# A change to a kernel

A Trainium2 kernel in Tile for eight cores. Each change is traced through the code before it is run; then its result is given, and at the end why.

## The inputs

From the reference program:

~~~python
D_MODEL = 1024
BATCH = 1
SEQ = 256
DEPTH = 2
GLA_HEADS = 4
GLA_DK = 128
GLA_DV = 128
GLA_LOWRANK = 16
GLA_GATE_NORM = 16.0
GLA_CHUNK = 64
MOBA_HEADS = 8
MOBA_HD = 64
MOBA_BLOCK = 256
MOBA_TOPK = 3
MOBA_QCHUNK = 64
ROPE_THETA = 10000.0
MLSTM_HEADS = 4
MLSTM_DQK = 64
MLSTM_DV = 128
MLSTM_CHUNK = 64
MLSTM_CONV = 4
D_FF = 4 * D_MODEL
N_BRANCH = 3
EPS = 1e-6
GLA_K = GLA_HEADS * GLA_DK
GLA_V = GLA_HEADS * GLA_DV
MOBA_W = MOBA_HEADS * MOBA_HD
MLSTM_QK = MLSTM_HEADS * MLSTM_DQK
MLSTM_V = MLSTM_HEADS * MLSTM_DV
IN_SPLITS = (GLA_K, GLA_K, GLA_V, GLA_V, GLA_LOWRANK,
             MOBA_W, MOBA_W, MOBA_W,
             MLSTM_QK, MLSTM_QK, MLSTM_V, MLSTM_V, MLSTM_HEADS, MLSTM_HEADS,
             N_BRANCH * D_MODEL)
D_IN = sum(IN_SPLITS)
kernel_name = "hybrid_gla_moba_mlstm_block"
_drawn_inputs = setup_float32
def setup_float32(seed: int = 0) -> dict:
    key = jax.random.key(0)
    ks = jax.random.split(key, 24)
    def nrm(k, shape, fan_in):
        return jax.random.normal(k, shape, jnp.float32) * (fan_in ** -0.5)
    def gain(k, shape):
        return 1.0 + 0.02 * jax.random.normal(k, shape, jnp.float32)
    f_bias = (jnp.linspace(3.0, 6.0, MLSTM_HEADS, dtype=jnp.float32)[None, :]
              + 0.1 * jax.random.normal(ks[10], (DEPTH, MLSTM_HEADS), jnp.float32))
    return {
        "x": jax.random.normal(ks[0], (BATCH, SEQ, D_MODEL), jnp.float32),
        "norm1_g": gain(ks[1], (DEPTH, D_MODEL)),
        "w_in": nrm(ks[2], (DEPTH, D_MODEL, D_IN), D_MODEL),
        "gla_a_up": nrm(ks[3], (DEPTH, GLA_LOWRANK, GLA_K), GLA_LOWRANK),
        "gla_a_b": 0.02 * jax.random.normal(ks[4], (DEPTH, GLA_K), jnp.float32),
        "gla_norm_g": gain(ks[5], (DEPTH, GLA_DV)),
        "moba_qn_g": gain(ks[6], (DEPTH, MOBA_HD)),
        "moba_kn_g": gain(ks[7], (DEPTH, MOBA_HD)),
        "mlstm_conv_w": nrm(ks[8], (DEPTH, MLSTM_CONV, 2 * MLSTM_QK), MLSTM_CONV),
        "mlstm_i_b": 0.1 * jax.random.normal(ks[9], (DEPTH, MLSTM_HEADS), jnp.float32),
        "mlstm_f_b": f_bias,
        "mlstm_norm_g": gain(ks[11], (DEPTH, MLSTM_DV)),
        "gate_b": 0.02 * jax.random.normal(ks[12], (DEPTH, N_BRANCH * D_MODEL), jnp.float32),
        "w_br_gla": nrm(ks[13], (DEPTH, GLA_V, D_MODEL), GLA_V),
        "w_br_moba": nrm(ks[14], (DEPTH, MOBA_W, D_MODEL), MOBA_W),
        "w_br_mlstm": nrm(ks[15], (DEPTH, MLSTM_V, D_MODEL), MLSTM_V),
        "w_out": nrm(ks[16], (DEPTH, D_MODEL, D_MODEL), D_MODEL),
        "norm2_g": gain(ks[17], (DEPTH, D_MODEL)),
        "w_ff1": nrm(ks[18], (DEPTH, D_MODEL, D_FF), D_MODEL),
        "w_ff2": nrm(ks[19], (DEPTH, D_FF, D_MODEL), D_FF),
    }
def setup_float32(seed=0):
    import zlib
    import numpy as np
    out = dict(_drawn_inputs(seed))
    spreads = {}
    factors = {'gla_a_b': 8.0,
     'gla_norm_g': 6.367,
     'moba_qn_g': 8.0,
     'moba_kn_g': 8.0,
     'mlstm_i_b': 8.0,
     'mlstm_norm_g': 7.184,
     'gate_b': 8.0}
    for name, (base, spread) in spreads.items():
        noise = np.random.default_rng([zlib.crc32(name.encode()), seed]).standard_normal(out[name].shape)
        drawn = base * np.exp(spread * noise) if base else spread * noise
        out[name] = __import__('jax').numpy.asarray(drawn.astype(out[name].dtype))
    for name, factor in factors.items():
        out[name] = (out[name] * factor).astype(out[name].dtype)
    return out
def setup_inputs():
    return {k: jnp.asarray(v).astype(jnp.bfloat16) for k, v in setup_float32(0).items()}
~~~

## The kernel

This version passes the check below. Parts that the changes do not touch are left out, as marked.

~~~python
import math
import numpy as np
import ml_dtypes
from concourse import bass, mybir
BF = mybir.dt.bfloat16
F32 = mybir.dt.float32
F32R = mybir.dt.float32r
AF = mybir.ActivationFunctionType
OP = mybir.AluOpType
AX = mybir.AxisListType
GR = [list(range(8))]
C8 = ("core_a", "core_b", "hbm")
# ... lines 13 to 24 left out
def _core_constants():
    cst = np.zeros((8, 128, 20), np.float32)
    t1 = np.zeros((8, 24, 129), np.float32)
    for c in range(8):
# ... lines 29 to 34 left out
        rows = np.zeros(128)
# ... lines 36 to 76 left out
def kernel(tc, ins, outs):
# ... lines 78 to 96 left out
    ):
        def ps(name, dt=F32):
            return pp.tile([128, 512 if dt == F32 else 1024], dt, tag="bank", name=name)
        def wt(shape, dt, name):
            return wp.tile(shape, dt, name=name)
        def at(shape, dt, name):
            return ap.tile(shape, dt, name=name)
        W = [dict() for _ in range(2)]
        w_in = ins["w_in"]
        def win(l, c0, n):
            return w_in[l][:, bass.ds(c0, n)].rearrange("(k p) n -> p k n", p=128)
        for l in range(2):
            w = W[l]
            w["low"] = wt([128, 8, 24], BF, f"wlow{l}")
            w["aup"] = wt([16, 128], BF, f"aup{l}")
            w["tok"] = wt([128, 8, 322], BF, f"wtok{l}")
            w["vg"] = wt([128, 8, 256], BF, f"wvg{l}")
# ... lines 114 to 116 left out
            w["bg"] = wt([128, 4, 128], BF, f"wbg{l}")
            w["bl"] = wt([128, 4, 128], BF, f"wbl{l}")
            w["bm"] = wt([128, 4, 128], BF, f"wbm{l}")
# ... lines 120 to 131 stand in the diff
            out = []
            if part == 0:
                out.append(eng.dma_start(out=w["tok"][:, :, 0:64], in_=win(l, pid * 64 + 2064, 64)))
                out.append(eng.dma_start(out=w["tok"][:, :, 64:128], in_=win(l, pid * 64 + 2576, 64)))
                out.append(eng.dma_start(out=w["tok"][:, :, 128:192], in_=win(l, pid * 64 + 3088, 64)))
            if part == 1:
                out.append(eng.dma_start(out=w["k"][:], in_=win(l, offk, 128)))
                out.append(eng.dma_start(out=w["q"][:], in_=win(l, offq, 128)))
            if part == 2:
                out.append(eng.dma_start(out=w["vg"][:, :, 0:128], in_=win(l, offv, 128)))
                out.append(eng.dma_start(out=w["vg"][:, :, 128:256], in_=win(l, offg, 128)))
            return out
        def load_gate(l, eng):
            w = W[l]
            return [eng.dma_start(out=w["gate"][:, :, br, :], in_=win(l, own + 5144 + br * 1024, 128)) for br in (0, 2, 1)]
        def load_mid(l, eng):
            w = W[l]
            return [
                eng.dma_start(out=w["bg"][:], in_=ins["w_br_gla"][l].rearrange("(k p) n -> p k n", p=128)),
                eng.dma_start(out=w["bl"][:], in_=ins["w_br_mlstm"][l].rearrange("(k p) n -> p k n", p=128)),
# ... lines 152 to 164 stand in the diff
        sy = nc.sync
        xtok = wt([128, 2, 1024], BF, "xtok")
        idb = wt([128, 128], BF, "idb")
# ... lines 168 to 177 stand in the diff
        half2 = (pid // 2) % 2
        offq = (1 - isM) * h4 * 128 + isM * (half2 * 128 + 3600)
        offk = (1 - isM) * (h4 * 128 + 512) + isM * (half2 * 128 + 3856)
        offv = h4 * 128 + isM * 3088 + 1024
        offg = h4 * 128 + isM * 3088 + 1536
        own = pid * 128
        g.dma_start(out=W[0]["aup"][:], in_=ins["gla_a_up"][0][:, bass.ds(h4 * 128, 128)])
        cst = wt([128, 152], F32, "cst")
        g.dma_start(out=cst[:], in_=d_cst[bass.ds(pid, 1), :, :].rearrange("a p f -> (a p) f"))
        t1 = cst[0:24, 20:149]
        sel = wt([6, 6, 128], BF, "sel")
        sy.dma_start(out=sel[:], in_=d_sel[:, :, :])
        load_front(0, sy, 0)
        rope = wt([128, 2, 3, 32], F32, "rope")
        sy.dma_start(out=rope[:].rearrange("p a b c -> p (a b c)"), in_=d_rope[:, :])
        rowa = wt([4, 128], BF, "rowa")
        v.memset(rowa[:], 0.0)
# ... lines 195 to 207 stand in the diff
        sy.dma_start(out=W[0]["q"][:], in_=win(0, offq, 128))
        load_front(0, sy, 2)
        cr = wt([13, 128], BF, "cr")
        def load_cr():
            g.dma_start(out=cr[0:2, :], in_=ins["norm2_g"][:, bass.ds(own, 128)])
            g.dma_start(out=cr[2:8, :], in_=ins["gate_b"].rearrange("l (br n) -> (l br) n", br=3)[:, bass.ds(own, 128)])
            g.dma_start(out=cr[8:10, :], in_=ins["gla_norm_g"][:, :])
            g.dma_start(out=cr[10:12, :], in_=ins["mlstm_norm_g"][:, :])
            g.dma_start(out=cr[12:13, :], in_=ins["norm1_g"][1:2, bass.ds(own, 128)])
        xown = wt([128, 2, 128], BF, "xown")
# ... lines 218 to 223 stand in the diff
        onesb = wt([128, 128], BF, "onesb")
        v.memset(onesb[:], 1.0)
# ... lines 226 to 229 left out
        rqk = wt([128, 2, 4, 64], F32R, "rqk")
        v.memset(rqk[:].bitcast(F32), 0.0)
        mhalf = wt([128, 4], F32, "mhalf")
        v.memset(mhalf[:], -0.5)
        qs = wt([128, 260], BF, "qs")
        ks = wt([128, 260], BF, "ks")
        v.memset(qs[:], 0.0)
# ... lines 237 to 243 left out
        wbank = pwm.tile([128, 256], F32, name="wbank")
        def warm(n):
# ... lines 246 to 262 stand in the diff
                for k in range(4):
                    pe.transpose(pt[0:24, k * 128:(k + 1) * 128], w["low"][:, z * 4 + k, :], idb[:])
                if z:
# ... lines 266 to 272 stand in the diff
                n = min(3, 8 - k0)
                pw = ps(f"pw{l}{k0}")
                for k in range(k0, k0 + n):
                    pe.matmul(pw[:, (k - k0) * 129:(k - k0 + 1) * 129], lhsT=lt[:, k * 128:(k + 1) * 128], rhs=gd[:], start=True, stop=True)
                dst = w["tok"][:, k0:k0 + n, 192:321]
                src = pw[:, 0:n * 129].rearrange("p (k e) -> p k e", e=129)
                if k0 == 3:
                    s.copy(dst, src)
                else:
                    v.tensor_copy(dst, src)
        xT = at([128, 2, 8, 128], BF, "xT")
# ... lines 284 to 289 stand in the diff
        rh = at([128, 2], F32, "rh")
        rg = at([128, 2], F32, "rg")
        erm = at([128, 2], F32, "erm")
        def rowscale():
            v.tensor_scalar(out=rm[:], in0=st[:], scalar1=1.0 / 1024, scalar2=EPS, op0=OP.mult, op1=OP.add)
            rpow = g.tensor_tensor(out=r[:], in0=rm[:], in1=mhalf[:, 0:2], op=OP.pow)
# ... lines 296 to 303 stand in the diff
                for b in range(2):
                    pe.transpose(pt[:, k * 256 + b * 128:k * 256 + b * 128 + 128], xtok[:, b, (hh * 2 + k) * 128:(hh * 2 + k + 1) * 128], idb[:])
            for k in range(2):
                kk = hh * 2 + k
                src = pt[:, k * 256:(k + 1) * 256].rearrange("p (b f) -> p b f", b=2)
                if k % 2:
# ... lines 310 to 315 stand in the diff
        v.tensor_copy(idf[:], idb[:])
        rows = {}
        def rows_a():
            bca = wt([128, 4, 128], F32, "bca")
            p = ps("pbca")
            for k in range(4):
                pe.matmul(p[:, k * 128:(k + 1) * 128], lhsT=sel[0:4, k, :], rhs=rowa[:], start=True, stop=True)
            s.copy(bca[:], p[:].rearrange("p (k f) -> p k f", k=4))
            rows["a"] = bca
        def rows_b():
            bcb = wt([128, 2, 128], F32, "bcb")
            p = ps("pbcb")
            for k in range(2):
                pe.matmul(p[:, k * 128:(k + 1) * 128], lhsT=sel[0:2, k, :], rhs=rowb[:], start=True, stop=True)
            s.activation(bcb[:, :, 0:64], p[:, 0:256].rearrange("p (k f) -> p k f", k=2)[:, :, 0:64], AF.Copy, scale=0.125)
            s.copy(bcb[:, :, 64:128], p[:, 0:256].rearrange("p (k f) -> p k f", k=2)[:, :, 64:128])
            rows["b"] = bcb
        def rows_conv():
            p = ps("pcb", BF)
            pe.transpose(p[:, 0:16], cb[:], idb[0:16, 0:16])
            c = wt([128, 16], F32, "colc")
            v.tensor_copy(c[:], p[:, 0:16])
            rows["conv"] = c
        def rows_r():
# ... lines 340 to 346 stand in the diff
            d, bca = cv[l], rows["a"]
            fi = wt([128, 1], F32, f"fi{l}")
            sc8 = wt([128, 8], F32, f"sc8{l}")
            yb = wt([128, 129], F32, f"yb{l}")
            v.tensor_tensor(out=sc8[:], in0=bca[:, 2 + l, 0:8], in1=cst[:, 9:17], op=OP.mult)
            v.tensor_reduce(out=yb[:, 128:129], in_=sc8[:, 0:4], axis=AX.X, op=OP.add)
            v.tensor_reduce(out=fi[:], in_=sc8[:, 4:8], axis=AX.X, op=OP.add)
            v.tensor_scalar(out=yb[:, 0:128], in0=bca[:, l, :], scalar1=cst[:, 17:18], scalar2=fi[:], op0=OP.mult, op1=OP.add)
            d["yb"] = yb
        def setup_conv(l, eng):
            d, col = cv[l], rows["conv"]
            cw = wt([128, 8], F32, f"cw{l}")
            eng.tensor_scalar(out=cw[:, 0:4], in0=col[:, l * 4:l * 4 + 4], scalar1=cst[:, 5:6], scalar2=None, op0=OP.mult)
            eng.tensor_scalar(out=cw[:, 4:8], in0=col[:, 8 + l * 4:12 + l * 4], scalar1=cst[:, 7:8], scalar2=None, op0=OP.mult)
            eng.tensor_tensor(out=cw[:, 3:4], in0=cw[:, 3:4], in1=cst[:, 6:7], op=OP.add)
            eng.tensor_tensor(out=cw[:, 7:8], in0=cw[:, 7:8], in1=cst[:, 8:9], op=OP.add)
            dg = wt([128, 8, 128], BF, f"dg{l}")
            d["dg"] = dg
            def build(ts, e):
                for t in ts:
                    if e is s:
                        s.activation(dg[:, t, :], idb[:], AF.Copy, scale=cw[:, t:t + 1])
                        continue
                    e.tensor_scalar(out=dg[:, t, :], in0=idb[:], scalar1=cw[:, t:t + 1], scalar2=None, op0=OP.mult)
            d["build"] = build
        def setup_rope(l):
            d = cv[l]
            TC = wt([128, 2, 2, 64], F32, f"TC{l}")
            TS = wt([128, 2, 2, 64], F32, f"TS{l}")
            gq = rows["b"][:, l, :].rearrange("p (w e) -> p w e", w=2)
            e = v if l == 0 else g
            e.tensor_tensor(
                out=TC[:].rearrange("p b w (h f) -> p b (w h) f", h=2),
                in0=rope[:, :, 0:1, :].to_broadcast([128, 2, 4, 32]),
                in1=rows["b"][:, l:l + 1, :].rearrange("p o (w f) -> p o w f", f=32).to_broadcast([128, 2, 4, 32]),
                op=OP.mult)
            for b in range(2):
                for h in range(2):
# ... lines 385 to 403 stand in the diff
        xres = at([128, 256], F32, "xres")
        def open_cc(outs_, sems, stream):
            cm = tc.collective(replica_groups=GR, shared_outs=outs_, sems=sems, stream=stream)
            return cm, cm.__enter__()
        def send(cc, z, dst, src, pattern="R p f -> S p R f", a2a=False, **kw):
            kw["rearrange" if a2a else "repeat"] = pattern
            return cc.remote_dma_broadcast_einops(dst, src, remote_sem=cc.sems[z], **kw)
        for l in range(2):
            w = W[l]
# ... lines 413 to 415 left out
            def row_mm(colt, name):
                p = ps(f"prb{name}{l}")
                for b in range(2):
                    pe.matmul(p[:, b * 128:(b + 1) * 128], lhsT=colt[:, b:b + 1].to_broadcast([128, 128]), rhs=idf[:], start=True, stop=True)
                o = at([128, 256], F32, f"row{name}")
                return o, p
            def proj(p, o, wk, k0=0, k1=8):
                for k in range(k0, k1):
                    pe.matmul(p[:, o:o + 256], lhsT=wk(k), rhs=xT[:, :, k, :], start=(k == 0), stop=(k == 7))
            rf = r[:].bitcast(F32)
            y = at([128, 2, 129], F32, "y")
            qkv = at([128, 2, 3, 64], F32, "qkv")
            mv = at([128, 2, 64], BF, "mv")
            sp = at([128, 2, 128], BF, "sp")
            sq = at([128, 64], F32, "sq")
            ss = at([128, 2, 2], F32, "ss")
            rn = at([128, 2, 2], F32, "rn")
            ro1 = at([128, 2, 2, 64], F32, "ro1")
            ro2 = at([128, 2, 2, 64], F32, "ro2")
            rk = at([128, 2, 64], F32, "rk")
            pQ = []
            pG = None
            if l == 0:
                rows_a()
# ... lines 440 to 445 stand in the diff
                    pe.matmul(p[:, 0:192], lhsT=xT[:, b, k, :], rhs=w["tok"][:, k, 0:192], start=(k == 0), stop=(k == 7))
                pQ.append(p)
# ... lines 448 to 455 stand in the diff
                        rows_conv()
# ... lines 457 to 496 stand in the diff
            pe.matmul(pM[:, 257:258], lhsT=tri[:, 0, :], rhs=sp[:, 1, 0:1], start=False, stop=True)
            pB = ps(f"pB{l}")
            pe.matmul(pB[:, 0:128], lhsT=sp[:, 0, :], rhs=tri[:, 1, :], start=True, stop=True)
# ... lines 500 to 531 stand in the diff
            s.activation(ek[:], pB[:, 0:256], AF.Exp, scale=cst[:, 1:2])
# ... lines 533 to 572 stand in the diff
            pe.matmul(pS[:, 128:256], lhsT=kd[:, 0:128], rhs=qx[:], start=True, stop=True)
            pmc = ps(f"pmc{l}")
            for b in range(2):
                pe.matmul(pmc[:, b:b + 1], lhsT=M[0:1, b * 128:(b + 1) * 128], rhs=onesf[0:1, 0:1], start=True, stop=True)
            pvproj(1)
# ... lines 578 to 637 left out
            pOm = ps(f"pOm{l}")
            pe.matmul(pOm[0:64, 0:128], lhsT=mv[:, 0, :], rhs=PT[:, 0:128], start=True, stop=True)
            pe.matmul(pOm[0:64, 128:256], lhsT=mv[:, 0, :], rhs=PT[:, 128:256], start=True, stop=False)
            pe.matmul(pOm[0:64, 128:256], lhsT=mv[:, 1, :], rhs=PT[:, 256:384], start=False, stop=True)
            s.copy(yM[:], pOm[0:64, 0:256])
            incm = send(ccY, 2, yMall[:], yM[:], "R (p k) f -> S (R p) k f", sizes={"k": 4})
# ... lines 644 to 646 left out
            for b in range(2):
                p = ps(f"pY{l}{b}", BF)
# ... lines 649 to 657 stand in the diff
                ccY.wait_inc(ccY.sems[b], inc, acquire=[yall[:, b]])
            cmY.__exit__(None, None, None)
# ... lines 660 to 664 left out
            if l == 0:
                po = ps("pown", BF)
                for b in range(2):
                    pe.transpose(po[:, b * 128:(b + 1) * 128], xown[:, b, :], idb[:])
# ... lines 669 to 675 left out
            for b in range(2):
                sl = slice(b * 128, (b + 1) * 128)
# ... lines 678 to 682 left out
            for b in range(2):
                p = ps(f"pgl{l}{b}")
# ... lines 685 to 687 left out
                pgl.append(p)
            mt2 = at([128, 256], F32, "mt2")
            for b in range(2):
                sl = slice(b * 128, (b + 1) * 128)
                v.scalar_tensor_tensor(out=mix[:, sl], in0=tg[:, 1, sl], scalar=1.0, in1=pbm[b][:, 0:128], op0=OP.add, op1=OP.mult)
            for b in range(2):
                sl = slice(b * 128, (b + 1) * 128)
                v.scalar_tensor_tensor(out=mt[:, sl], in0=tg[:, 0, sl], scalar=1.0, in1=pgl[b][:, 0:128], op0=OP.add, op1=OP.mult)
                v.scalar_tensor_tensor(out=mt2[:, sl], in0=tg[:, 2, sl], scalar=1.0, in1=pgl[b][:, 128:256], op0=OP.add, op1=OP.mult)
# ... lines 697 to 702 stand in the diff
            cmX.__exit__(None, None, None)
# ... lines 704 to 711 stand in the diff
            px = []
            for b in range(2):
                sl = slice(b * 128, (b + 1) * 128)
                p = ps(f"px{l}{b}")
                for k in range(8):
                    pe.matmul(p[:, 0:128], lhsT=w["out"][:, k, :], rhs=mixall[:, b, k, :], start=(k == 0), stop=(k == 7))
                px.append(p)
                evx = v.scalar_tensor_tensor(out=xg[:, sl], in0=p[:, 0:128], scalar=d["g2h"][:], in1=xrg[:, sl], op0=OP.mult, op1=OP.add)
                inc = send(ccZ, b, xall[:, b], xg[:, sl])
            warm(6)
            for b in range(2):
# ... lines 723 to 731 stand in the diff
                    pe.matmul(p[:, b:b + 1], lhsT=sqt[:, b * 128:(b + 1) * 128], rhs=onesb[:, 0:1], start=True, stop=True)
                so = at([128, 2], F32, f"so{name}")
                ev = v.tensor_copy(so[:], p[:, 0:2])
                return so, ev
            def stat_sum(sa, name):
                t = at([128, 2], F32, f"stt{name}")
                v.tensor_reduce(out=t[:], in_=sa[:].rearrange("p r c -> p c r"), axis=AX.X, op=OP.add)
# ... lines 739 to 747 stand in the diff
            cmZ.__exit__(None, None, None)
            rec = at([128, 2, 8, 128], BF, "rec")
            cmF, ccF = open_cc([rec[:, 0], rec[:, 1]], 2, "f")
            hT = at([128, 2, 4, 128], BF, "hT")
            rl = at([128, 2, 4, 128], F32, "rl")
# ... lines 753 to 761 stand in the diff
            for b in range(2):
                for z in range(2):
                    p = ps(f"pu{l}{b}{z}")
                    for m in (2 * z, 2 * z + 1):
                        for k in range(8):
                            pe.matmul(p[:, (m % 2) * 128:(m % 2) * 128 + 128], lhsT=w["f1"][:, k, m * 128:(m + 1) * 128], rhs=xall[:, b, k, :], start=(k == 0), stop=(k == 7))
                    s.activation(rl[:, b, 2 * z:2 * z + 2, :], p[:, 0:256].rearrange("p (m f) -> p m f", m=2), AF.Relu)
                    v.tensor_tensor(out=hT[:, b, 2 * z:2 * z + 2, :], in0=rl[:, b, 2 * z:2 * z + 2, :], in1=rl[:, b, 2 * z:2 * z + 2, :], op=OP.mult)
                if b == 0:
                    st2 = stat_sum(sab, "b")
                    v.tensor_scalar(out=rrm[:], in0=st2[:], scalar1=1.0 / 1024, scalar2=EPS, op0=OP.mult, op1=OP.add)
# ... lines 773 to 775 left out
            def ff2(b, z):
                p = ps(f"pf{l}{b}{z}")
                for m in (2 * z, 2 * z + 1):
                    for k in range(4):
                        pe.matmul(p[:, (m % 2) * 128:(m % 2) * 128 + 128], lhsT=w["f2"][:, k, m * 128:(m + 1) * 128], rhs=hT[:, b, k, :], start=(k == 0), stop=(k == 3))
                dst = part[:, b, 2 * z:2 * z + 2, :]
                src = p[:, 0:256].rearrange("p (m f) -> p m f", m=2)
                return s.copy(dst, src) if z % 2 else v.tensor_copy(dst, src)
            for z in range(4):
                evp = ff2(0, z)
            inc = send(ccF, 0, rec[:, 0], part[:, 0], "R p S f -> S p R f", True)
            if l == 0:
# ... lines 788 to 793 stand in the diff
                fold_b(1, *folded)
                rrrow, prr = row_mm(rr, "rr")
                s.copy(rrrow[:], prr[:, 0:256])
            for b in range(2):
                ccF.wait_inc(ccF.sems[b], inc, acquire=[rec[:, b]])
            cmF.__exit__(None, None, None)
            x3 = at([128, 256], F32, f"x3{l}")
            if l == 0:
                xTn = at([128, 2, 8, 128], BF, "xTn")
# ... lines 803 to 825 stand in the diff
                def pend1(ccT=ccT, saa=saa, sqa=sqa, stat_cols=stat_cols):
                    so, ev = stat_cols(sqa, "a")
                    incs = send(ccT, 2, saa[:], so[:])
                    after(load_front(1, sy, 2), ev)
                    return incs
                def pend2(incs, ccT=ccT, cmT=cmT, saa=saa, stat_sum=stat_sum):
                    ccT.wait_inc(ccT.sems[2], incs, acquire=[saa[:]])
                    cmT.__exit__(None, None, None)
                    return stat_sum(saa, "a")
                xT = xTn
                xres = x3
            else:
# ... lines 838 to 846 left out
                for b in range(2):
# ... lines 848 to 851 left out
                    inc = send(ccO, b, oall[:, b], xz[:, b, :])
                for b in range(2):
                    ccO.wait_inc(ccO.sems[b], inc, acquire=[oall[:, b]])
# ... lines 855 to 857 left out
~~~

## The check

Each version is built for the chip and then run in the instruction-level simulator with its race detector on. The run must end, and the outputs must be finite and agree with the reference within bounds. A version can fail by a data race, a semaphore race, a deadlock, NaN or inf, wrong values, a read of memory that it has not written, or a refusal by the build. The simulator fills memory that was never written with NaN and refuses most reads of bytes that still belong to an earlier tile. Tile gives a tile its slot at its first write; tiles of one tag take their slots in the order in which the code first writes them, while other ready work may be reordered; a deadlock over slots is found when the kernel is built.

## Change 1, to the kernel above

~~~diff
--- before.py
+++ after.py
@@ -120,12 +120,11 @@
             w["out"] = wt([128, 8, 128], BF, f"wout{l}")
             w["f1"] = wt([128, 8, 512], BF, f"wf1{l}")
             w["f2"] = wt([128, 4, 1024], BF, f"wf2{l}")
-        def load_small(l, eng, eng2):
+        def load_small(l, eng):
             w = W[l]
             return [
                 eng.dma_start(out=w["low"][:, :, 0:16], in_=win(l, 2048, 16)),
                 eng.dma_start(out=w["low"][:, :, 16:24], in_=win(l, 5136, 8)),
-                eng2.dma_start(out=w["aup"][:], in_=ins["gla_a_up"][l][:, bass.ds(h4 * 128, 128)]),
             ]
         def load_front(l, eng, part):
             w = W[l]
@@ -152,13 +151,12 @@
                 eng.dma_start(out=w["bm"][:], in_=ins["w_br_moba"][l].rearrange("(p k) n -> p k n", p=128)),
                 eng.dma_start(out=w["out"][:], in_=ins["w_out"][l].rearrange("(p k) n -> p k n", p=128)),
             ]
-        def load_ff(l, eng, z):
-            w = W[l]
-            if z < 2:
-                h = slice(z * 4, z * 4 + 4)
-                return [eng.dma_start(out=w["f1"][:, h], in_=ins["w_ff1"][l].rearrange("(k p) n -> p k n", p=128)[:, h])]
-            c = slice((z - 2) * 512, (z - 1) * 512)
-            return [eng.dma_start(out=w["f2"][:, :, c], in_=ins["w_ff2"][l].rearrange("(k p) n -> p k n", p=128)[:, :, c])]
+        def load_f1(l, eng, zs):
+            src = ins["w_ff1"][l].rearrange("(k p) n -> p k n", p=128)
+            return [eng.dma_start(out=W[l]["f1"][:, 2 * z:2 * z + 2], in_=src[:, 2 * z:2 * z + 2]) for z in zs]
+        def load_f2(l, eng):
+            src = ins["w_ff2"][l].rearrange("(k p) n -> p k n", p=128)
+            return [eng.dma_start(out=W[l]["f2"][:, :, c * 512:c * 512 + 512], in_=src[:, :, c * 512:c * 512 + 512]) for c in range(2)]
         def after(dmas, event):
             for dma in dmas:
                 tc.add_manual_dep(dma.ins, event.ins.name, SYNC, reason="paced prefetch")
@@ -168,10 +166,10 @@
         ca = wt([16, 128], BF, "ca")
         sy.dma_start(out=xtok[:, 0, :], in_=x[0][0:128, :])
         s.dma_start(out=idb[:], in_=d_idb[:, :])
-        s.dma_start(out=xtok[:, 1, :], in_=x[0][128:256, :])
-        sy.dma_start(out=W[0]["low"][:, :, 0:16], in_=win(0, 2048, 16))
+        sy.dma_start(out=xtok[:, 1, :], in_=x[0][128:256, :])
+        s.dma_start(out=ca[:], in_=ins["norm1_g"].rearrange("l (k p) -> (l k) p", p=128))
+        s.dma_start(out=W[0]["low"][:, :, 0:16], in_=win(0, 2048, 16))
         s.dma_start(out=W[0]["low"][:, :, 16:24], in_=win(0, 5136, 8))
-        s.dma_start(out=ca[:], in_=ins["norm1_g"].rearrange("l (k p) -> (l k) p", p=128))
         pid = nc.partition_id()
         isM = pid // 4
         h4 = pid % 4
@@ -195,13 +193,13 @@
         g.dma_start(out=rowa[0:2, :], in_=ins["gla_a_b"][:, bass.ds(h4 * 128, 128)])
         g.dma_start(out=rowa[2:4, 0:4], in_=ins["mlstm_i_b"][:, :])
         g.dma_start(out=rowa[2:4, 4:8], in_=ins["mlstm_f_b"][:, :])
-        rowb = wt([2, 128], BF, "rowb")
-        g.dma_start(out=rowb[0:2, 0:64], in_=ins["moba_qn_g"][:, :])
-        g.dma_start(out=rowb[0:2, 64:128], in_=ins["moba_kn_g"][:, :])
         cb = wt([16, 128], BF, "cb")
         conv = ins["mlstm_conv_w"].rearrange("l t c -> (l t) c")
         g.dma_start(out=cb[0:8, :], in_=conv[:, bass.ds(half2 * 128, 128)])
         g.dma_start(out=cb[8:16, :], in_=conv[:, bass.ds(half2 * 128 + 256, 128)])
+        rowb = wt([2, 128], BF, "rowb")
+        g.dma_start(out=rowb[0:2, 0:64], in_=ins["moba_qn_g"][:, :])
+        g.dma_start(out=rowb[0:2, 64:128], in_=ins["moba_kn_g"][:, :])
         pk = wt([128, 6, 128], BF, "pk")
         sy.dma_start(out=W[0]["k"][:], in_=win(0, offk, 128))
         sy.dma_start(out=pk[:], in_=d_pk[:, :, :])
@@ -218,6 +216,7 @@
         load_gate(0, sy)
         load_mid(0, sy)
         sy.dma_start(out=xown[:], in_=x[0][:, bass.ds(own, 128)].rearrange("(b p) d -> p b d", p=128))
+        sy.dma_start(out=W[1]["aup"][:], in_=ins["gla_a_up"][1][:, bass.ds(h4 * 128, 128)])
         tri = pk
         up = pk[:, 4, :]
         low = pk[:, 5, :]
@@ -246,17 +245,15 @@
             for _ in range(n):
                 pe.matmul(wbank[:], lhsT=onesb[:], rhs=zer[:], start=True, stop=True)
         table(AF.Softplus)
-        warm(14)
-        pca = ps("pca", BF)
-        pe.transpose(pca[:, 0:16], ca[:], idb[0:16, 0:16])
+        warm(8)
         g1c = wt([128, 16], F32, "g1c")
-        v.tensor_copy(g1c[:], pca[:, 0:16])
         idf = wt([128, 128], F32R, "idf")
+        gds = [wt([24, 129], BF, f"gd{l}") for l in range(2)]
+        def make_gd(l):
+            v.tensor_copy(gds[l][:], t1)
+            v.scalar_tensor_tensor(out=gds[l][0:16, 0:128], in0=W[l]["aup"][:], scalar=cst[0:16, 17:18], in1=t1[0:16, 0:128], op0=OP.mult, op1=OP.add)
         def fold_a(l):
             w = W[l]
-            gd = wt([24, 129], BF, f"gd{l}")
-            v.tensor_copy(gd[:], t1)
-            v.scalar_tensor_tensor(out=gd[0:16, 0:128], in0=w["aup"][:], scalar=cst[0:16, 17:18], in1=t1[0:16, 0:128], op0=OP.mult, op1=OP.add)
             lt = wt([24, 1024], BF, f"lt{l}")
             for z in range(2):
                 pt = ps(f"plow{l}{z}", BF)
@@ -266,7 +263,7 @@
                     s.copy(lt[:, z * 512:z * 512 + 512], pt[0:24, 0:512])
                 else:
                     v.tensor_copy(lt[:, 0:512], pt[0:24, 0:512])
-            return lt, gd
+            return lt, gds[l]
         def fold_b(l, lt, gd):
             w = W[l]
             for k0 in (0, 3, 6):
@@ -284,6 +281,9 @@
         st = at([128, 2], F32, "st")
         sqd = at([128, 2, 1024], BF, "sqd")
         s.activation(sqd[:, 0, :], xtok[:, 0, :], AF.Square, accum_out=st[:, 0:1])
+        pca = ps("pca", BF)
+        pe.transpose(pca[:, 0:16], ca[:], idb[0:16, 0:16])
+        s.copy(g1c[:], pca[:, 0:16])
         v.scalar_tensor_tensor(out=sqd[:, 1, :], in0=xtok[:, 1, :], scalar=1.0, in1=xtok[:, 1, :], op0=OP.mult, op1=OP.mult, accum_out=st[:, 1:2])
         rm = at([128, 2], F32, "rm")
         r = at([128, 2], F32R, "r")
@@ -296,8 +296,8 @@
             g.tensor_scalar(out=rh[:], in0=r[:].bitcast(F32), scalar1=0.5, scalar2=None, op0=OP.mult)
             g.tensor_scalar(out=rg[:], in0=r[:].bitcast(F32), scalar1=cst[:, 3:4], scalar2=None, op0=OP.mult)
             return rpow
+        load_cr()
         rowscale()
-        load_cr()
         for hh in range(4):
             pt = ps(f"pxt{hh}", BF)
             for k in range(2):
@@ -310,6 +310,7 @@
                     s.activation(xT[:, :, kk, :], src, AF.Copy, scale=g1c[:, kk:kk + 1])
                 else:
                     v.tensor_scalar(out=xT[:, :, kk, :], in0=src, scalar1=g1c[:, kk:kk + 1], scalar2=None, op0=OP.mult)
+        make_gd(0)
         lt0 = fold_a(0)
         warm(4)
         fold_b(0, *lt0)
@@ -340,7 +341,7 @@
             p = ps("pcr", BF)
             pe.transpose(p[:, 0:13], cr[:], idb[0:13, 0:13])
             c = wt([128, 13], F32, "colr")
-            v.tensor_copy(c[:], p[:, 0:13])
+            s.copy(c[:], p[:, 0:13])
             rows["r"] = c
         cv = [dict(), dict()]
         def setup_gate(l):
@@ -385,19 +386,19 @@
                     hs = slice(h * 32, h * 32 + 32)
                     e.tensor_tensor(out=TS[:, b, :, hs], in0=rope[:, b, 1 + h:2 + h, :].to_broadcast([128, 2, 32]), in1=gq[:, :, 32 - h * 32:64 - h * 32], op=OP.mult)
             d["TC"], d["TS"] = TC, TS
-        def setup_rest(l):
+        def setup_rest(l, e):
             d, col = cv[l], rows["r"]
             hb = wt([128, 3], F32, f"hb{l}")
-            v.tensor_scalar(out=hb[:], in0=col[:, 2 + 3 * l:5 + 3 * l], scalar1=0.5, scalar2=None, op0=OP.mult)
+            e.tensor_scalar(out=hb[:], in0=col[:, 2 + 3 * l:5 + 3 * l], scalar1=0.5, scalar2=None, op0=OP.mult)
             d["hb"] = hb
             g2h = wt([128, 1], F32, f"g2h{l}")
-            v.tensor_scalar(out=g2h[:], in0=col[:, l:1 + l], scalar1=0.5, scalar2=None, op0=OP.mult)
+            e.tensor_scalar(out=g2h[:], in0=col[:, l:1 + l], scalar1=0.5, scalar2=None, op0=OP.mult)
             d["g2h"] = g2h
             d["g2"] = col[:, l:1 + l]
             gn = wt([128, 2], F32, f"gn{l}")
-            v.tensor_scalar(out=gn[:, 0:1], in0=col[:, 8 + l:9 + l], scalar1=cst[:, 3:4], scalar2=0.5, op0=OP.mult, op1=OP.mult)
-            v.tensor_scalar(out=gn[:, 1:2], in0=col[:, 10 + l:11 + l], scalar1=cst[:, 4:5], scalar2=0.5, op0=OP.mult, op1=OP.mult)
-            v.tensor_tensor(out=gn[:, 0:1], in0=gn[:, 0:1], in1=gn[:, 1:2], op=OP.add)
+            e.tensor_scalar(out=gn[:, 0:1], in0=col[:, 8 + l:9 + l], scalar1=cst[:, 3:4], scalar2=0.5, op0=OP.mult, op1=OP.mult)
+            e.tensor_scalar(out=gn[:, 1:2], in0=col[:, 10 + l:11 + l], scalar1=cst[:, 4:5], scalar2=0.5, op0=OP.mult, op1=OP.mult)
+            e.tensor_tensor(out=gn[:, 0:1], in0=gn[:, 0:1], in1=gn[:, 1:2], op=OP.add)
             d["gn"] = gn[:, 0:1]
         for b in range(2):
             v.tensor_copy(va[:, b, 128:129], cst[:, 4:5])
@@ -440,6 +441,8 @@
                 rows_b()
                 setup_gate(0)
                 setup_rope(0)
+            else:
+                incs = pend1()
             for b in range(2):
                 p = ps(f"pQ{l}{b}")
                 for k in range(8):
@@ -448,8 +451,6 @@
                 s.copy(qkv[:, b].rearrange("p w e -> p (w e)"), p[:, 0:192])
                 for c in range(2):
                     s.activation(sq[:], p[:, c * 64:c * 64 + 64], AF.Square, scale=0.125, accum_out=ss[:, b, c:c + 1])
-                if l == 1 and b == 0:
-                    incs = pend1()
                 if b == 0:
                     pG = ps(f"pG{l}")
                     if l == 0:
@@ -457,40 +458,37 @@
                 for k in range(8):
                     pe.matmul(pG[:, b * 129:b * 129 + 129], lhsT=xT[:, b, k, :], rhs=w["tok"][:, k, 192:321], start=(k == 0), stop=(k == 7))
             TC, TS = d["TC"], d["TS"]
-            def rotate(b):
-                v.tensor_tensor(out=ro2[:, b, :, 0:32], in0=qkv[:, b, 0:2, 32:64], in1=TS[:, b, :, 0:32], op=OP.mult)
-                v.tensor_tensor(out=ro2[:, b, :, 32:64], in0=qkv[:, b, 0:2, 0:32], in1=TS[:, b, :, 32:64], op=OP.mult)
-                v.tensor_tensor(out=ro1[:, b], in0=qkv[:, b, 0:2, :], in1=TC[:, b], op=OP.mult)
-                v.tensor_tensor(out=rqk[:, b, 0, :], in0=ro1[:, b, 0, :], in1=ro2[:, b, 0, :], op=OP.add)
-                v.tensor_tensor(out=rk[:, b, :], in0=ro1[:, b, 1, :], in1=ro2[:, b, 1, :], op=OP.add)
-            rotate(0)
-            if l == 0:
-                setup_conv(0, v)
-                d["build"](range(4, 8), v)
+            def rotate(b, e):
+                e.tensor_tensor(out=ro2[:, b, :, 0:32], in0=qkv[:, b, 0:2, 32:64], in1=TS[:, b, :, 0:32], op=OP.mult)
+                e.tensor_tensor(out=ro2[:, b, :, 32:64], in0=qkv[:, b, 0:2, 0:32], in1=TS[:, b, :, 32:64], op=OP.mult)
+                e.tensor_tensor(out=ro1[:, b], in0=qkv[:, b, 0:2, :], in1=TC[:, b], op=OP.mult)
+                e.tensor_tensor(out=rqk[:, b, 0, :], in0=ro1[:, b, 0, :], in1=ro2[:, b, 0, :], op=OP.add)
+                e.tensor_tensor(out=rk[:, b, :], in0=ro1[:, b, 1, :], in1=ro2[:, b, 1, :], op=OP.add)
             if l == 1:
+                rotate(0, v)
                 st = pend2(incs)
                 rpow = rowscale()
-                after(load_gate(1, sy) + load_mid(1, sy), rpow)
+                after(load_gate(1, sy) + load_mid(1, sy) + load_f1(1, sy, range(2)), rpow)
+            else:
+                setup_conv(0, g)
+                d["build"](range(4, 8), s)
+                d["build"](range(4), g)
             cmY, ccY = open_cc([yall[:, 0], yall[:, 1], yMall[:]], 3, "y")
             for b in range(2):
                 v.scalar_tensor_tensor(out=y[:, b, :], in0=pG[:, b * 129:b * 129 + 129], scalar=rf[:, b:b + 1], in1=d["yb"][:], op0=OP.mult, op1=OP.add)
                 s.activation(sp[:, b, :], y[:, b, 0:128], AF.Softplus)
             table(AF.Exp)
             if l == 0:
-                d["build"](range(4), s)
+                rotate(0, v)
             v.tensor_scalar(out=erm[:], in0=rm[:], scalar1=EPS, scalar2=None, op0=OP.mult)
-            rotate(1)
-            v.tensor_tensor(out=ss[:], in0=ss[:], in1=erm[:].rearrange("p (b o) -> p b o", o=1).to_broadcast([128, 2, 2]), op=OP.add)
+            rotate(1, v if l == 0 else g)
+            (v if l == 0 else g).tensor_tensor(out=ss[:], in0=ss[:], in1=erm[:].rearrange("p (b o) -> p b o", o=1).to_broadcast([128, 2, 2]), op=OP.add)
             g.tensor_tensor(out=rn[:].rearrange("p b w -> p (b w)"), in0=ss[:].rearrange("p b w -> p (b w)"), in1=mhalf[:], op=OP.pow)
-            for b in range(2):
-                g.tensor_scalar(out=mv[:, b, :], in0=qkv[:, b, 2, :], scalar1=rf[:, b:b + 1], scalar2=None, op0=OP.mult)
+            rrow, prb = row_mm(r, "r")
+            v.tensor_copy(rrow[:], prb[:, 0:256])
             pk_ = ps(f"pk{l}")
             proj(pk_, 0, lambda k: w["k"][:, k, :])
-            rrow, prb = row_mm(r, "r")
-            v.tensor_copy(rrow[:], prb[:, 0:256])
             v.tensor_tensor(out=ks[:, 3:259], in0=pk_[:, 0:256], in1=rrow[:], op=OP.mult)
-            pq_ = ps(f"pq{l}")
-            proj(pq_, 0, lambda k: w["q"][:, k, :], 0, 4)
             pM = ps(f"pM{l}")
             pe.matmul(pM[:, 256:257], lhsT=tri[:, 0, :], rhs=sp[:, 0, 0:1], start=True, stop=True)
             pe.matmul(pM[:, 257:258], lhsT=onesb[:], rhs=sp[:, 0, 0:1], start=True, stop=False)
@@ -500,32 +498,33 @@
             pe.matmul(pB[:, 128:256], lhsT=sp[:, 1, :], rhs=tri[:, 2, :], start=True, stop=True)
             pe.matmul(pB[:, 258:259], lhsT=sp[:, 0, :], rhs=tri[:, 3, 0:1], start=True, stop=False)
             pe.matmul(pB[:, 258:259], lhsT=sp[:, 1, :], rhs=tri[:, 3, 1:2], start=False, stop=True)
-            proj(pq_, 0, lambda k: w["q"][:, k, :], 4, 8)
+            pq_ = ps(f"pq{l}")
+            proj(pq_, 0, lambda k: w["q"][:, k, :])
             u = at([128, 2], F32, "u")
             ur = at([128, 2], F32R, "ur")
             bpc = at([128, 2], F32, "bpc")
             v.tensor_scalar(out=bpc[:], in0=pM[:, 256:258], scalar1=cst[:, 4:5], scalar2=None, op0=OP.mult)
-            for b in range(2):
-                v.tensor_scalar(out=rqk[:, b, 2, :], in0=rk[:, b, :], scalar1=rn[:, b, 1:2], scalar2=None, op0=OP.mult)
             v.tensor_tensor(out=ur[:], in0=bpc[:], in1=y[:, :, 128], op=OP.add)
             v.tensor_tensor(out=u[:], in0=bpc[:], in1=y[:, :, 128], op=OP.add)
-            pT = [ps(f"pTq{l}"), ps(f"pTk{l}")]
-            for i in range(2):
-                for b in range(2):
-                    pe.matmul(pT[i][:, b * 128:b * 128 + 128], lhsT=rqk[:, b, 2 * i:2 * i + 2, :].rearrange("p a e -> p (a e)"), rhs=idf[:], start=True, stop=True)
             for b in range(2):
                 pe.matmul(pM[:, b * 128:(b + 1) * 128], lhsT=ur[:, b:b + 1].to_broadcast([128, 128]), rhs=idf[:], start=True, stop=True)
             v.tensor_tensor(out=qs[:, 3:259], in0=pq_[:, 0:256], in1=rrow[:], op=OP.mult)
-            qkT = at([64, 512], F32R, "qkT")
-            v.tensor_copy(qkT[:, 256:512], pT[1][0:64, 0:256])
             M = at([128, 256], F32, "M")
             v.tensor_tensor_scan(out=M[:], data0=pM[:, 0:256], data1=zer[:], initial=0.0, op0=OP.max, op1=OP.max)
+            for b in range(2):
+                v.tensor_scalar(out=rqk[:, b, 2, :], in0=rk[:, b, :], scalar1=rn[:, b, 1:2], scalar2=None, op0=OP.mult)
             pck = ps(f"pck{l}")
             for t in range(4):
                 pe.matmul(pck[:, 0:256], lhsT=d["dg"][:, 4 + t, :], rhs=ks[:, t:t + 256], start=(t == 0), stop=(t == 3))
+            pT = [ps(f"pTq{l}"), ps(f"pTk{l}")]
             pcq = ps(f"pcq{l}")
-            for t in range(4):
-                pe.matmul(pcq[:, 0:256], lhsT=d["dg"][:, t, :], rhs=qs[:, t:t + 256], start=(t == 0), stop=(t == 3))
+            for i in range(2):
+                for b in range(2):
+                    pe.matmul(pT[i][:, b * 128:b * 128 + 128], lhsT=rqk[:, b, 2 * i:2 * i + 2, :].rearrange("p a e -> p (a e)"), rhs=idf[:], start=True, stop=True)
+                if i == 0:
+                    for t in range(4):
+                        pe.matmul(pcq[:, 0:256], lhsT=d["dg"][:, t, :], rhs=qs[:, t:t + 256], start=(t == 0), stop=(t == 3))
+            qkT = at([64, 512], F32R, "qkT")
             ek = at([128, 256], F32, "ek")
             eq = at([128, 256], F32, "eq")
             ecc = at([128, 1], F32, "ecc")
@@ -533,40 +532,44 @@
             s.activation(eq[:], pB[:, 0:256], AF.Exp, scale=cst[:, 0:1], bias=cst[:, 2:3])
             s.activation(ecc[:], pB[:, 258:259], AF.Exp, scale=cst[:, 0:1])
             s.copy(qkT[:, 0:256], pT[0][0:64, 0:256])
+            kd = at([128, 256], BF, "kd")
+            v.tensor_tensor(out=kd[:], in0=pck[:, 0:256], in1=ek[:], op=OP.mult)
+            v.tensor_copy(qkT[:, 256:512], pT[1][0:64, 0:256])
+            pV = [ps(f"pV{l}{b}") for b in range(2)]
+            def pvproj(b, k0=0, k1=8):
+                for k in range(k0, k1):
+                    pe.matmul(pV[b][:, 0:256], lhsT=xT[:, b, k, :], rhs=w["vg"][:, k, :], start=(k == 0), stop=(k == 7))
+            if l == 1:
+                pvproj(0, 0, 4)
             pA2 = ps(f"pA2{l}")
             pe.matmul(pA2[:, 0:128], lhsT=idb[:], rhs=low, start=True, stop=False)
             pe.matmul(pA2[:, 0:128], lhsT=qkT[:, 0:128], rhs=qkT[:, 256:384], start=False, stop=True)
             pe.matmul(pA2[:, 128:256], lhsT=qkT[:, 128:256], rhs=qkT[:, 256:384], start=True, stop=True)
             pe.matmul(pA2[:, 256:384], lhsT=idb[:], rhs=low, start=True, stop=False)
             pe.matmul(pA2[:, 256:384], lhsT=qkT[:, 128:256], rhs=qkT[:, 384:512], start=False, stop=True)
+            if l == 0:
+                rows_r()
+            pvproj(0, 4 * l)
             DM = at([128, 2, 128], F32, "DM")
             for b in range(2):
                 g.tensor_tensor(out=DM[:, b, :], in0=M[:, b * 128:(b + 1) * 128], in1=up, op=OP.add)
+            for b in range(2):
+                g.tensor_scalar(out=mv[:, b, :], in0=qkv[:, b, 2, :], scalar1=rf[:, b:b + 1], scalar2=None, op0=OP.mult)
+            if l == 0:
+                setup_rest(0, g)
             D = at([128, 384], F32, "D")
             s.activation(D[:, 128:256], M[:, 128:256], AF.Exp, scale=-1.0, bias=u[:, 0:1])
             for b in range(2):
                 s.activation(D[:, b * 256:b * 256 + 128], DM[:, b, :], AF.Exp, scale=-1.0, bias=u[:, b:b + 1])
             qd = at([128, 256], BF, "qd")
-            kd = at([128, 256], BF, "kd")
             qx = at([128, 128], BF, "qx")
             nm = at([128, 2], F32, "nm")
             nmr = at([128, 2], F32, "nmr")
-            v.tensor_tensor(out=kd[:], in0=pck[:, 0:256], in1=ek[:], op=OP.mult)
             v.tensor_tensor(out=qd[:], in0=pcq[:, 0:256], in1=eq[:], op=OP.mult)
             v.tensor_scalar(out=qx[:], in0=qd[:, 128:256], scalar1=ecc[:], scalar2=None, op0=OP.mult)
             v.tensor_reduce(out=nm[:, 0:1], in_=pA2[:, 0:128], axis=AX.X, op=OP.max, negate=True)
             v.tensor_reduce(out=nm[:, 1:2], in_=pA2[:, 128:384], axis=AX.X, op=OP.max, negate=True)
             v.tensor_tensor(out=nmr[:], in0=nm[:], in1=rn[:, :, 0], op=OP.mult)
-            pV = []
-            def pvproj(b):
-                p = ps(f"pV{l}{b}")
-                for k in range(8):
-                    pe.matmul(p[:, 0:256], lhsT=xT[:, b, k, :], rhs=w["vg"][:, k, :], start=(k == 0), stop=(k == 7))
-                pV.append(p)
-            if l == 0:
-                rows_r()
-                setup_rest(0)
-            pvproj(0)
             pS = ps(f"pS{l}")
             pe.matmul(pS[:, 0:128], lhsT=kd[:, 0:128], rhs=qd[:, 0:128], start=True, stop=True)
             pe.matmul(pS[:, 256:384], lhsT=kd[:, 128:256], rhs=qd[:, 128:256], start=True, stop=True)
@@ -649,9 +652,7 @@
                 pe.transpose(p[:, 0:128], yt[:, b, :], idb[:])
                 evy = v.tensor_scalar(out=yT[:, b * 128:(b + 1) * 128], in0=p[:, 0:128], scalar1=d["gn"], scalar2=None, op0=OP.mult)
                 inc = send(ccY, b, yall[:, b], yT[:, b * 128:(b + 1) * 128])
-            if l == 0:
-                after(load_small(1, sy, sy), evy)
-            after(load_ff(l, sy, 0) + load_ff(l, sy, 1), evy)
+            after(load_f1(l, sy, range(3) if l == 0 else range(2, 4)), evy)
             pg2 = gproj(2)
             ccY.wait_inc(ccY.sems[2], incm, acquire=[yMall[:]])
             for b in range(2):
@@ -697,6 +698,8 @@
                 v.tensor_tensor(out=mt[:, sl], in0=mt[:, sl], in1=mix[:, sl], op=OP.add)
                 evm = v.tensor_tensor(out=mixb[:, sl], in0=mt[:, sl], in1=mt2[:, sl], op=OP.add)
                 inc = send(ccX, b, mixall[:, b], mixb[:, sl], "R (p k) f -> S (R p) k f", sizes={"k": 8})
+            if l == 0:
+                after(load_f1(0, sy, range(3, 4)), evm)
             warm(10)
             for b in range(2):
                 ccX.wait_inc(ccX.sems[b], inc, acquire=[mixall[:, b]])
@@ -704,8 +707,6 @@
             xall = at([128, 2, 8, 128], BF, "xall")
             sab = at([128, 8, 2], F32, f"sab{l}")
             cmZ, ccZ = open_cc([xall[:, 0], xall[:, 1], sab[:]], 3, "z")
-            if l == 0:
-                folded = fold_a(1)
             xg = at([128, 256], BF, "xg")
             x2 = at([128, 256], F32, "x2")
             sqb = at([128, 256], BF, "sqb")
@@ -723,9 +724,6 @@
                 sl = slice(b * 128, (b + 1) * 128)
                 v.scalar_tensor_tensor(out=x2[:, sl], in0=px[b][:, 0:128], scalar=0.5, in1=xres[:, sl], op0=OP.mult, op1=OP.add)
                 s.activation(sqb[:, sl], x2[:, sl], AF.Square)
-            if l == 0:
-                x2g = at([128, 256], F32, "x2g")
-                s.activation(x2g[:], x2[:], AF.Copy, scale=rows["r"][:, 12:13])
             def stat_cols(sqt, name):
                 p = ps(f"pst{name}{l}")
                 for b in range(2):
@@ -739,9 +737,9 @@
                 return t
             so, evs = stat_cols(sqb, "b")
             incs = send(ccZ, 2, sab[:], so[:])
-            after(load_ff(l, sy, 2) + load_ff(l, sy, 3), evs)
-            if l == 0:
-                after(load_front(1, sy, 0), evs)
+            after(load_f2(l, sy), evs)
+            if l == 0:
+                after(load_small(1, sy) + load_front(1, sy, 0), evs)
             for b in range(2):
                 ccZ.wait_inc(ccZ.sems[b], inc, acquire=[xall[:, b]])
             ccZ.wait_inc(ccZ.sems[2], incs, acquire=[sab[:]])
@@ -753,9 +751,10 @@
             rr = at([128, 2], F32R, "rr")
             rrm = at([128, 2], F32, "rrm")
             if l == 0:
+                make_gd(1)
                 setup_rope(1)
                 setup_gate(1)
-                setup_rest(1)
+                setup_rest(1, v)
                 setup_conv(1, v)
                 cv[1]["build"](range(4), g)
                 cv[1]["build"](range(4, 8), v)
@@ -788,6 +787,8 @@
                 after([sy.dma_start(out=W[1]["k"][:], in_=win(1, offk, 128))], evp)
             for z in range(4):
                 evp = ff2(1, z)
+                if l == 0 and z == 1:
+                    folded = fold_a(1)
             send(ccF, 1, rec[:, 1], part[:, 1], "R p S f -> S p R f", True)
             if l == 0:
                 after([sy.dma_start(out=W[1]["q"][:], in_=win(1, offq, 128))], evp)
@@ -803,23 +804,18 @@
                 saa = at([128, 8, 2], F32, "saa")
                 cmT, ccT = open_cc([xTn[:, 0], xTn[:, 1], saa[:]], 3, "t")
                 xg3 = at([128, 256], BF, "xg3")
-                rrg = at([128, 256], F32, "rrg")
                 sqa = at([128, 256], BF, "sqa")
-                s.activation(rrg[:], rrrow[:], AF.Copy, scale=rows["r"][:, 12:13])
                 table(AF.Softplus)
-                pr = []
                 for b in range(2):
                     sl = slice(b * 128, (b + 1) * 128)
                     p = ps(f"pr{l}{b}")
                     for k in range(8):
                         pe.matmul(p[:, 0:128], lhsT=idb[:], rhs=rec[:, b, k, :], start=(k == 0), stop=(k == 7))
-                    pr.append(p)
                     warm(3 if b == 0 else 9)
-                    v.tensor_tensor(out=x3[:, sl], in0=p[:, 0:128], in1=rrg[:, sl], op=OP.mult)
-                    evt = v.tensor_tensor(out=xg3[:, sl], in0=x3[:, sl], in1=x2g[:, sl], op=OP.add)
-                    inc = send(ccT, b, xTn[:, b], xg3[:, sl])
                     v.tensor_tensor(out=x3[:, sl], in0=p[:, 0:128], in1=rrrow[:, sl], op=OP.mult)
                     v.tensor_tensor(out=x3[:, sl], in0=x3[:, sl], in1=x2[:, sl], op=OP.add)
+                    v.tensor_scalar(out=xg3[:, sl], in0=x3[:, sl], scalar1=rows["r"][:, 12:13], scalar2=None, op0=OP.mult)
+                    inc = send(ccT, b, xTn[:, b], xg3[:, sl])
                     s.activation(sqa[:, sl], x3[:, sl], AF.Square)
                 for b in range(2):
                     ccT.wait_inc(ccT.sems[b], inc, acquire=[xTn[:, b]])
~~~

### Trace

1. Hunks, in order.
 - `load_small` loses the `aup` DMA. `load_ff` becomes `load_f1` (four slices of two k) and `load_f2` (two column halves).
 - The first loads change queue and order; the `rowb` and `cb` loads swap.
 - `W[1]["aup"]` is loaded early on `sy`.
 - `pca` and `g1c` move; `gd` leaves `fold_a` for `gds` and `make_gd`.
 - `load_cr` goes before `rowscale`; `rows_r` copies on `s`; `setup_rest` takes an engine.
 - `pend1` moves to the head of layer 1. `rotate` takes an engine; layer 0's conv set-up goes to `g` and `s`.
 - Middle section: `prb`, `pk`, `pq`, `pck`, `pTq`, `pcq`, `pTk`, `pV`, `pA2` (PSUM tag "bank"), `mv` and `kd` are reordered.
 - Prefetch pacing changes (`evy`, `evm`, `evs`, `rpow`).
 - `fold_a(1)` moves into `ff2(1, z)`; `make_gd(1)` goes beside `setup_rope(1)`.
 - `x2g`, `rrg`, `pr` and `evt` go; `xg3` comes from `x3`.

2. Are all weight bytes still loaded? `f1` has 8 k. For layer 0, `range(3)` gives k 0:2, 2:4, 4:6 and `range(3, 4)` gives 6:8. For layer 1, `range(2)` gives 0:4 after `rpow` and `range(2, 4)` gives 4:8 after `evy`. The source is sliced by the same k, so rows match. `load_f2` covers columns 0:512 and 512:1024 for both layers. `W[0]` and `W[1]` have separate names (`wf1{l}`), so there is no reuse. Each pacing event precedes its DMA in the code: `evm` is the last `mixb` add, and its load stands after that loop. No cycle of manual edges arises.

3. Who writes `W[1]["aup"]` and `W[1]["low"]` before their readers? `aup` is loaded by `sy.dma_start(out=W[1]["aup"][:], ...)`, after `h4 = pid % 4`; its reader is `make_gd(1)` during layer 0's feed-forward. `low` is loaded by `load_small(1, sy)` after `evs`, with columns 0:16 and 16:24 both written; its reader, `fold_a(1)`, runs at `z == 1` of `ff2(1, z)`, later in code. Tile orders both. Layer 0's `aup` keeps its `g` DMA.

4. Is `gd` complete when `fold_b` reads it? `make_gd(0)` stands just before `lt0 = fold_a(0)`, and `make_gd(1)` precedes `fold_b(1, *folded)`. Each copies all of `t1` [24,129], then overwrites [0:16, 0:128]. `gds[l]` is returned under the same pair. `folded` is bound at `l == 0 and z == 1`, before its use under `l == 0`. Closed.

5. Is `g1c` written before `xT`? `s.copy(g1c[:], pca[:, 0:16])` precedes the `hh` loop that reads `g1c[:, kk:kk + 1]`. `pca` comes from `ca` and `idb`, both loaded. A ScalarE read of bf16 in PSUM is legal; the Trainium skill's PSUM page allows reads of any dtype at element alignment. The same covers `s.copy(c[:], p[:, 0:13])`.

6. Does any moved GpSimd instruction touch PSUM, which the Trainium skill's PSUM page forbids?
 - `setup_conv(0, g)` reads `rows["conv"]`, an SBUF tile that `rows_conv` writes at b == 0, plus `cst`.
 - `build(range(4), g)` reads `idb` and `cw`.
 - `setup_rest(0, g)` reads `rows["r"]`, the SBUF copy, and `cst`.
 - `rotate(1, g)` reads `qkv`, `TS`, `TC`, `ro1` and `ro2`; `qkv` was copied out of `pQ` by `s.copy`.
 - `ss` and `erm` are SBUF.
 None reads PSUM. The F32R output of `rotate` on `g` has the kind of `r`, which `g` already writes for the PE.

7. Order of layer 0's new operands. `d["build"]` is set in `setup_conv(0, g)` just before its two calls: taps 4 to 7 on `s`, 0 to 3 on `g`, so all 8 `dg` slices are written before `pck` and `pcq`. `rotate(0, v)` stands before `rotate(1, v)` and both precede `rqk[:, b, 2, :]` and `pT`. `rows_r()` precedes `setup_rest(0, g)`, which now stands earlier than before relative to the gates and `d["gn"]`.

8. `pend1` at the head of layer 1: is anything unready? It reads `sqa`, written in layer 0 by `s.activation(sqa[:, sl], x3[:, sl], AF.Square)` for both b. It sends `so` to `saa` on `ccT.sems[2]`; `cmT` stays open until `pend2`, which waits on `incs` from that same send. No other send uses index 2 of `ccT`, so one count meets one wait. The closure's `stat_cols` takes `l` = 1 for a name only. Each core sends without needing anything of layer 1, so the waits cannot form a ring.

9. PSUM tag order. The bank count is in lines left out. First writes now run `prb`, `pk`, `pM`, `pB`, `pq`, `pck`, `pTq`, `pcq`, `pTk`, then `pA2`, `pcr`, `pV0` (layer 0) or `pV0`, `pA2` (layer 1), then `pS`, `pmc`, `pV1`. `pT` and `pV` are declared early, but a slot comes at first write. Could a tile be held by something that needs a later one?
 - `prb` ends with `rrow`; `pk` with `ks`; `pq` with `qs`.
 - `pM` ends with `bpc` and the scan; its second matmuls need `ur`, from `pM` and `y`.
 - `pB` ends with three Exp reads; `pck` with `kd`, which needs `ek` of the earlier `pB`.
 - `pTq` and `pTk` end with the `qkT` copies; `pcq` with `qd`, which needs `eq`.
 By data, every one ends on earlier tiles only. By `pS` the possibly held ones are `pA2`, `pV0` and, in layer 0, `pcr`, as in the old order. `plow10` and `plow11` end with copies into `lt`, and each `pf` tile with its copy. No cycle by data.

10. Accumulation groups. In layer 1, `pvproj(0, 0, 4)` opens `pV0` with `start` at k = 0, `pA2` runs, then `pvproj(0, 4)` ends with `stop` at k = 7. Could a start flag clear its bits? The PSUM page says the clearing stays in one bank, and `pA2` is another tile, hence another bank. In layer 0 `4 * l` is 0, so k 0 to 7 run at once. `pTq`, `pcq` and `pTk` interleave in three banks. In `pM` the 257:258 group is opened and closed before the later starts at 0:256. `pq` is now unsplit.

11. `mv`, `kd` and `M`: `mv` moves after `DM` on `g`, while its reader `pOm` is far later. `kd` is written after `ek` and `pck`, and read by `pS`. `row_mm(r, "r")` runs after `rowscale` in both layers, and `idf` is filled in the prologue.

12. `xg3`: before, p·(rr·g) + x2·g; now (p·rr + x2)·g with g = `rows["r"][:, 12:13]`. These are equal apart from fp32 rounding ahead of one bf16 store. `x3` is complete before the scaling, and the removed names have no printed reader left. Two `send`s still use sems 0 and 1, each waited on afterwards. Is `x3` overwritten between the send and `sqa`? No, only read.

13. Space: `x2g` and `rrg` go, 1 KiB each per partition; `gd` and `aup` keep their sizes. Nothing grows.

14. Weighing. The riskiest new access is the split `pV0` accumulation around `pA2`, closed by separate banks and `start=(k == 0)`. Next is `fold_a(1)` reading late-loaded `low`, closed by `load_small(1, sy)` standing before it under Tile's tracking. The unprinted bank count leaves a small doubt over slots. No fault stands, so the change should pass.

Verdict before the run: it passes the check (chance of passing: 88 in 100).

### Result

The version passed the check.

## Why change 1 passed

A near version read memory that it had not written, or went out of bounds:

~~~text
concourse.bass_interp.WorkerFailure: Worker process crashed during simulation: 1 (exit code 1), 2 (exit code 1), 3 (exit code 1), 4 (exit code 1), 5 (exit code 1), 6 (exit code 1), 7 (exit code 1), 8 (exit code 1)
Worker 1 raised RuntimeError: Attempt to read data for sbuf tensor qkT_488 (id: 95) accessed memory that's uninitialized
(The other workers' errors are in this exception's `raised`, and on stderr.)
~~~

From that version to this one:

~~~diff
--- before.py
+++ after.py
@@ -533,4 +533,7 @@
             s.activation(ecc[:], pB[:, 258:259], AF.Exp, scale=cst[:, 0:1])
             s.copy(qkT[:, 0:256], pT[0][0:64, 0:256])
+            kd = at([128, 256], BF, "kd")
+            v.tensor_tensor(out=kd[:], in0=pck[:, 0:256], in1=ek[:], op=OP.mult)
+            v.tensor_copy(qkT[:, 256:512], pT[1][0:64, 0:256])
             pV = [ps(f"pV{l}{b}") for b in range(2)]
             def pvproj(b, k0=0, k1=8):
@@ -560,10 +563,7 @@
                 s.activation(D[:, b * 256:b * 256 + 128], DM[:, b, :], AF.Exp, scale=-1.0, bias=u[:, b:b + 1])
             qd = at([128, 256], BF, "qd")
-            kd = at([128, 256], BF, "kd")
             qx = at([128, 128], BF, "qx")
             nm = at([128, 2], F32, "nm")
             nmr = at([128, 2], F32, "nmr")
-            v.tensor_tensor(out=kd[:], in0=pck[:, 0:256], in1=ek[:], op=OP.mult)
-            v.tensor_copy(qkT[:, 256:512], pT[1][0:64, 0:256])
             v.tensor_tensor(out=qd[:], in0=pcq[:, 0:256], in1=eq[:], op=OP.mult)
             v.tensor_scalar(out=qx[:], in0=qd[:, 128:256], scalar1=ecc[:], scalar2=None, op0=OP.mult)
~~~

The near version broke at the second half of `qkT`. `s.copy(qkT[:, 0:256], pT[0][0:64, 0:256])` fills only columns 0:256. The `pA2` matmuls read the rest as `rhs=qkT[:, 256:384]` and `rhs=qkT[:, 384:512]`.

Tile takes a read's dependency from writes already traced, so the write of columns 256:512 must stand in the code before those matmuls. In the passing version `v.tensor_copy(qkT[:, 256:512], pT[1][0:64, 0:256])` stands after the `s.copy` and the `kd` product, ahead of `pA2`.

In the near version that copy stood after the `D` activations, hence after the `pA2` reads. The matmuls then had no producer for those columns, and the simulator stopped: "sbuf tensor qkT_488 ... accessed memory that's uninitialized". The message names the tensor and not the reader, but every line between the `s.copy` and the late copy is printed, and the `pA2` matmuls hold the only reads of those columns there. The deciding rule, that bytes must be written before a read, comes from the check's description and the message.

`kd` moved by the same lines, but its printed reads (the `pS` matmuls) come later in both versions, so it explains nothing here. The other rewiring holds too: `make_gd(l)` precedes `fold_b`, and `build` fills all eight `dg` slices before `pck` and `pcq`.

On a chip. No chip run of this version is shown, and a pass in the simulator leaves that open.

The trace in hindsight. The forecast was right, but no step tested the line that the near version got wrong. Step 9 mentions it only as a slot release: "`pTq` and `pTk` end with the `qkT` copies". Step 11 follows `mv`, `kd` and `M` and passes over `qkT`; step 14 ranks split `pV0` accumulation as riskiest instead.

What the trace lacks is a check of each half of `qkT` against its readers. Step 9 left the bank count open, since those lines are left out; the pass settles that the build finds no deadlock over slots. Step 10's bank separation is consistent with the pass.

To carry over. When a change moves the copies that fill one tile in parts, check for each column range that its write stands in the code before the first matmul that reads it, not merely that the tile is written somewhere.
